# A change to a kernel

A Trainium2 kernel in Tile. Each change is traced through the code before it is run; then its result is given, and at the end why.

## The inputs

From the reference program:

~~~python
D_MODEL = 1024
BATCH = 1
SEQ = 1024
DEPTH = 1
HEAD_DIM = 64
A_HEADS = 4
A_VDIM = 2 * HEAD_DIM
B_HEADS = 8
B_KV_HEADS = 2
B_WINDOW = 128
C_HEADS = 8
C_KV_HEADS = 2
CMP_BLOCK = 32
CMP_STRIDE = 16
CMP_HIDDEN = 256
SEL_BLOCK = 64
N_SELECT = 16
C_WINDOW = 512
MIX_WIDTH = B_HEADS * HEAD_DIM
N_BRANCH = 3
D_FF = 4 * D_MODEL
NUM_BUCKETS = 32
MAX_DISTANCE = 128
TOTAL_HEADS = A_HEADS + B_HEADS + C_HEADS
Q_BLOCK = 128
SEL_Q_BLOCK = 64
NEG_INF = -1e30
FORCE_BONUS = 1e4
EPS = 1e-6
SPLIT_SIZES = (
    A_HEADS * 2 * HEAD_DIM,
    A_HEADS * 2 * HEAD_DIM,
    A_HEADS * A_VDIM,
    B_HEADS * HEAD_DIM,
    B_KV_HEADS * HEAD_DIM,
    B_KV_HEADS * HEAD_DIM,
    C_HEADS * HEAD_DIM,
    6 * C_KV_HEADS * HEAD_DIM,
    C_HEADS * 3,
    N_BRANCH * D_MODEL,
)
IN_COLS = sum(SPLIT_SIZES)
kernel_name = 'hybrid_gated_diffattn_swa_nsa'
_drawn_inputs = setup_inputs
def setup_inputs(seed: int = 0) -> dict:
    key = jax.random.key(seed)
    ks = jax.random.split(key, 17)
    def nrm(k, shape, scale):
        return jax.random.normal(k, shape, jnp.float32) * scale
    return {
        'x': nrm(ks[0], (BATCH, SEQ, D_MODEL), 1.0),
        'w_in': nrm(ks[1], (DEPTH, D_MODEL, IN_COLS), D_MODEL ** -0.5),
        'qk_gain': 1.0 + nrm(ks[2], (DEPTH, 8, HEAD_DIM), 0.1),
        'diff_lambda': nrm(ks[3], (DEPTH, 4, HEAD_DIM), 0.1),
        'diff_subln': 1.0 + nrm(ks[4], (DEPTH, A_VDIM), 0.1),
        'sinks': nrm(ks[5], (DEPTH, B_HEADS), 0.5),
        'cmp_pos': nrm(ks[6], (DEPTH, 2, CMP_BLOCK, HEAD_DIM), 0.5),
        'cmp_w1': nrm(ks[7], (DEPTH, 2, CMP_BLOCK * HEAD_DIM, CMP_HIDDEN), (CMP_BLOCK * HEAD_DIM) ** -0.5),
        'cmp_w2': nrm(ks[8], (DEPTH, 2, CMP_HIDDEN, HEAD_DIM), CMP_HIDDEN ** -0.5),
        'w_branch': nrm(ks[9], (DEPTH, N_BRANCH, MIX_WIDTH, D_MODEL), MIX_WIDTH ** -0.5),
        'w_out': nrm(ks[10], (DEPTH, D_MODEL, D_MODEL), D_MODEL ** -0.5),
        'norm_mix': 1.0 + nrm(ks[11], (DEPTH, D_MODEL), 0.1),
        'norm_mlp': 1.0 + nrm(ks[12], (DEPTH, D_MODEL), 0.1),
        'w_up': nrm(ks[13], (DEPTH, D_MODEL, D_FF), D_MODEL ** -0.5),
        'w_down': nrm(ks[14], (DEPTH, D_FF, D_MODEL), D_FF ** -0.5),
        'rel_bias': nrm(ks[15], (NUM_BUCKETS, TOTAL_HEADS), 0.5),
    }
def setup_inputs(seed=0):
    import zlib
    import numpy as np
    out = dict(_drawn_inputs(seed))
    spreads = {}
    factors = {'diff_lambda': 8.0, 'sinks': 8.0}
    for name, (base, spread) in spreads.items():
        noise = np.random.default_rng([zlib.crc32(name.encode()), seed]).standard_normal(out[name].shape)
        drawn = base * np.exp(spread * noise) if base else spread * noise
        out[name] = __import__('jax').numpy.asarray(drawn.astype(out[name].dtype))
    for name, factor in factors.items():
        out[name] = (out[name] * factor).astype(out[name].dtype)
    return out
~~~

## The kernel

This version passes the check below. Parts that the changes do not touch are left out, as marked.

~~~python
import math
import numpy as np
import concourse.bacc as bacc
import concourse.bass as bass
import concourse.tile as tile
from concourse import mybir
from concourse.bass_utils import run_bass_kernel_spmd
from concourse.masks import make_identity
F32 = mybir.dt.float32
F32R = mybir.dt.float32r
AF = mybir.ActivationFunctionType
ALU = mybir.AluOpType
AX = mybir.AxisListType
P = 128
S = 1024
D = 1024
NT = S // P
KT = D // P
HD = 64
EPS = 1e-6
BIG = 1e30
FF = 4096
NB = 3
LAM_INIT = 0.8 - 0.6 * math.exp(-0.0)
GELU_C = math.sqrt(2.0 / math.pi)
# ... lines 26 to 54 left out
PACE = (1.6, 1.4144, 1.156, 1.392, 1.45, 1.7)
GATES = (2, 2, 12, 1, 4, 2)
STEP = ((1.702, 0.1048), (2.2511, 0.078), (1.85, 0.078))
DIST = 2
WR = 4
WRC = 2
SLACK, AHEAD, URGENT = 1.91, 31, 155
class Kernel:
    def __init__(self, tc, a, stop=None, taps=None):
        self.tc, self.nc, self.a = tc, tc.nc, a
        self.taps = taps or {}
        self.n = 0
    def tap(self, name, src):
        if name in self.taps:
            self.nc.sync.dma_start(self.taps[name], src)
    def split(self, hi, lo, src, eng=None):
        nc = self.nc
        nc.scalar.activation(hi, src, AF.Copy)
        (eng or nc.vector).tensor_tensor(lo, src, hi.bitcast(F32), op=ALU.subtract)
    def weight(self, src, n, eng=None, pool=None, bufs=None, tag="w"):
        nc = self.nc
        pool = pool or self.wp
        rp, rn = self.raws.pop(0) if self.raws else (pool, self.wr_bufs)
        raw = rp.tile([P, self.w_n], F32, name="wr", tag="wr", bufs=rn)
        hi, lo = self.parts(pool, bufs, tag)
        self.last_load = nc.sync.dma_start(raw[:, 0:n], src).ins
        self.split(hi[:, 0:n], lo[:, 0:n], raw[:, 0:n], eng or nc.gpsimd)
        return hi, lo
    def parts(self, pool=None, bufs=None, tag="w"):
        pool = pool or self.wp
        if self.other is not None:
            self.turn += 1
            pool = self.other if self.turn % 2 else pool
        return [pool.tile([P, self.w_n], F32R, name=tag + x, tag=tag + x, bufs=bufs or self.w_bufs) for x in "hl"]
    def spare(self, k):
        return self.nc.vector if self.alone and k % 2 else self.nc.gpsimd
    def mm3(self, out, lh, ll, rh, rl, first, last, more=False):
        mm = self.nc.tensor.matmul
        mm(out, lh, rh, start=first, stop=False, skip_group_check=more)
        mm(out, lh, rl, start=False, stop=False, skip_group_check=more)
        mm(out, ll, rh, start=False, stop=last, skip_group_check=more)
    def rnorm(self, out, ss, n, width):
        nc = self.nc
        nc.vector.tensor_scalar(out, ss, 1.0 / n, EPS, op0=ALU.mult, op1=ALU.add)
        nc.gpsimd.tensor_tensor(out, out, self.nhalf[:, 0:width], op=ALU.pow)
    def norm_transpose(self, xt, gain, pool, psum, hh, hl, t):
        nc = self.nc
        xn = pool.tile([P, D], F32, name="xn", tag="xn", bufs=2)
        ss = pool.tile([P, 2], F32, name="ss", tag="ss", bufs=2)
# ... lines 104 to 106 left out
        def transposes():
            for half in range(2):
                ps = psum()
                for i in range(4):
                    k = half * 4 + i
                    nc.tensor.transpose(ps[:, i * P:(i + 1) * P], xn[:, k * P:(k + 1) * P], self.ident)
                v = ps.rearrange("p (k j) -> p k j", j=P)
                self.split(hh[:, half * 4:half * 4 + 4, t * P:(t + 1) * P],
                           hl[:, half * 4:half * 4 + 4, t * P:(t + 1) * P], v)
        return transposes
    def flush(self):
        if self.lag and self.turn - self.lag[0][0] >= 2:
            self.lag.pop(0)[1]()
# ... lines 120 to 132 left out
    def run(self):
        tc, nc, a = self.tc, self.nc, self.a
        PS = bass.MemoryType.PSUM
# ... lines 136 to 140 left out
        self.dram = tc.alloc_tile_pool(name="dram", bufs=1, space=bass.MemoryType.DRAM)
        cst = self.cst = tc.alloc_tile_pool(name="cst", bufs=1, side="left")
        ca = self.ca = tc.alloc_tile_pool(name="ca", bufs=1, side="left")
        kw = dict(bufs=1, reuse_waits="tile")
        hp = tc.alloc_tile_pool(name="hT", bufs=1, side="right")
        self.hh = hp.tile([P, KT, S], F32R, name="hh")
        self.hl = hp.tile([P, KT, S], F32R, name="hl")
        ps = tc.alloc_tile_pool(name="ps", bufs=1, space=PS)
        mm2 = lambda: ps.tile([P, 512], F32, name="mm", tag="mm", bufs=2)
        self.sc = lambda: ps.tile([P, 512], F32, name="sc", tag="sc", bufs=3)
        self.tr = lambda dt=F32: ps.tile([P, 512], dt, name="tr", tag="tr", bufs=2)
        self.ac = lambda: ps.tile([P, 256], F32, name="ac", tag="ac", bufs=1)
        self.sq = tc.alloc_tile_pool(name="sq", side="left", **kw)
        self.states = [tc.alloc_tile_pool(name=f"s{i}", side="left", **kw) for i in range(2)]
        self.st_n, self.tm_n = 7 * S, 768
        self.wp = self.rp = tc.alloc_tile_pool(name="wp", side="left", **kw)
        self.w_n, self.wr_bufs, self.w_bufs = 396, WR, 8
        self.od = self.dram.tile([12, P, S], F32, name="od")
        self.gd = self.dram.tile([24, P, S], F32, name="gd")
        self.yd = self.dram.tile([KT, P, S], F32, name="yd")
        self.next_gate = 0
        self.mm, self.alone, self.raws = self.sc, True, []
        with tc.tile_pool(name="p0", side="right", **kw) as p0:
            g = p0.tile([P, D], F32, name="g")
            xs, late = [], []
            def load(t):
                if t < NT:
                    xs.append(p0.tile([P, D], F32, name="x", tag="x", bufs=2))
                    nc.scalar.dma_start(xs[t], a["x"][t * P:(t + 1) * P, :])
            def norm(t):
                if t < NT:
                    late.append(self.norm_transpose(xs[t], g, p0, self.tr, self.hh, self.hl, t))
# ... lines 173 to 193 left out
        with tc.tile_pool(name="cp", side="right", **kw) as cp:
            w1 = self.states[0].tile([P, 7, 4, 256], F32, name="w1", tag="st", bufs=1)
# ... lines 196 to 202 left out
        self.at = tc.alloc_tile_pool(name="at", side="right", **kw)
# ... lines 204 to 224 left out
        self.wp = tc.alloc_tile_pool(name="wp", side="left", **kw)
        self.w_n, self.wr_bufs, self.w_bufs = 512, WRC, 4
        self.sq = self.rp = tc.alloc_tile_pool(name="sp", side="left", **kw)
        self.states = [self.sq]
        self.st_n, self.tm_n = 10368, 1024
        self.at = tc.alloc_tile_pool(name="at", side="right", **kw)
        self.cmask = self.at.tile([P, NT, 64], F32, name="cmask", tag="cmask", bufs=1)
# ... lines 232 to 253 left out
        ps = tc.alloc_tile_pool(name="ps2", bufs=1, space=PS)
        self.mm = lambda: ps.tile([P, 512], F32, name="mm", tag="mm", bufs=6)
        self.tr = lambda dt=F32: ps.tile([P, 512], dt, name="tr", tag="tr", bufs=2)
# ... lines 257 to 260 left out
    def idents(self):
        nc = self.nc
        self.ident = self.cst.tile([P, P], F32, name="ident")
        make_identity(nc, self.ident)
        self.identr = self.ca.tile([P, P], F32R, name="identr")
        nc.vector.tensor_copy(self.identr, self.ident)
        self.nhalf = self.cst.tile([P, 8], F32, name="nhalf")
        nc.vector.memset(self.nhalf, -0.5)
        self.gk = self.ca.tile([P, 3, HD], F32, name="gk")
        self.gsw = self.ca.tile([P, 2, HD], F32, name="gsw")
    def constants(self, tmp):
        nc, a, c = self.nc, self.a, self.ca
        ld = nc.sync.dma_start
        gains = tmp.tile([P, 8, HD], F32, name="gains")
# ... lines 275 to 281 left out
        dl = tmp.tile([P, 4, HD], F32, name="dl")
        ld(dl, a["diff_lambda"].broadcast_to([P, 4, HD]))
        pr = tmp.tile([P, 2, HD], F32, name="pr")
        nc.vector.tensor_tensor(pr, dl[:, 0:4:2, :], dl[:, 1:4:2, :], op=ALU.mult)
        ls = tmp.tile([P, 4], F32, name="ls")
        nc.vector.tensor_reduce(ls[:, 0:2], pr, axis=AX.X, op=ALU.add)
        nc.scalar.activation(ls[:, 2:4], ls[:, 0:2], AF.Exp)
        self.nlam = c.tile([P, 1], F32, name="nlam")
        stt(self.nlam, ls[:, 3:4], -LAM_INIT, ls[:, 2:3], op0=ALU.add, op1=ALU.subtract)
        self.subln = c.tile([P, 1], F32, name="subln")
        ld(self.subln, a["diff_subln"])
        nc.vector.tensor_scalar(self.subln, self.subln, 1.0 - LAM_INIT, None, op0=ALU.mult)
        self.sink = c.tile([P, 2, 8], F32, name="sink")
        ld(self.sink[:, 0, :], a["sinks"].broadcast_to([P, 8]))
        nc.vector.tensor_scalar(self.sink[:, 1, :], self.sink[:, 0, :], -1.0, None, op0=ALU.mult)
        self.wmask = c.tile([P, P], F32, name="wmask")
        ld(self.wmask, a["c_wmask"])
        self.cval = c.tile([P, 1], F32, name="cval")
        ld(self.cval, a["c_cval"])
        self.pos = c.tile([P, 2, 16], F32, name="pos")
        ld(self.pos, a["cmp_pos"])
        self.cgate = c.tile([P, NT, 24], F32, name="cgate")
        self.kct = c.tile([P, 2, P], F32R, name="kct")
        self.vct = c.tile([64, 2, P], F32R, name="vct")
    def bias_vectors(self, pool):
        nc, a = self.nc, self.a
        rb = pool.tile([32, 20], F32, name="rb")
        nc.sync.dma_start(rb, a["rel_bias"])
        oh = pool.tile([32, 2, 384], F32, name="oh")
        nc.sync.dma_start(oh, a["c_oh"])
        mk = pool.tile([20, 2, 384], F32, name="mk")
        nc.sync.dma_start(mk, a["c_mk"])
        bv = pool.tile([20, 2, 384], F32, name="bv")
# ... lines 315 to 318 left out
        self.bs = self.dram.tile([20, 2, 384], F32, name="bs")
        nc.sync.dma_start(self.bs, bv)
        self.bd = [self.dram.tile([4, P, 384], F32, name=f"bd{i}") for i in range(5)]
    def spread_bias(self, i):
        b = self.bs[4 * i, int(i in (1, 2))]
        src = bass.AP(tensor=b.tensor, offset=b.offset, ap=[[0, P], [768, 4], [1, 384]])
        with self.tc.issue_after(self.last_load):
            self.nc.sync.dma_start(self.bd[i].rearrange("h p j -> p h j"), src)
    def load_bias(self, heads):
        nc = self.nc
        self.bias = self.at.tile([P, 4, 256], F32, name="bias", tag="bias", bufs=1)
        for i, h in enumerate(heads):
            b = self.bd[h // 4][h % 4]
            src = bass.AP(tensor=b.tensor, offset=b.offset + 127, ap=[[383, P], [1, 256]])
            nc.sync.dma_start(self.bias[:, i, :], src)
    def compress_inputs(self, cp):
        nc, a = self.nc, self.a
        wk = [self.weight(a["wk"][k], 256, self.spare(k)) for k in range(KT)]
        z = [[cp.tile([P, 512], F32, name="z", tag="z", bufs=4) for _ in range(2)] for _ in range(2)]
# ... lines 338 to 353 left out
    def compress(self, cp, z, w1):
# ... lines 355 to 357 left out
        for kv in range(2):
            xf = cp.tile([P, 16, 2, 64], F32, name="xf", tag="xf", bufs=1)
# ... lines 360 to 367 left out
            xh = cp.tile([P, 16, P], F32R, name="xh", tag="xh", bufs=1)
            xl = cp.tile([P, 16, P], F32R, name="xl", tag="xl", bufs=1)
# ... lines 370 to 381 left out
            u = cp.tile([P, 256], F32, name="u", tag="u", bufs=1)
            v = cp.tile([P, 256], F32, name="v", tag="v", bufs=2)
# ... lines 384 to 390 left out
        for kv in range(2):
# ... lines 392 to 394 left out
            yh = cp.tile([P, 256], F32R, name="yh", tag="xh", bufs=1)
            yl = cp.tile([P, 256], F32R, name="yl", tag="xl", bufs=1)
# ... lines 397 to 403 left out
            if kv == 0:
                kn = cp.tile([P, 64], F32, name="kn")
                ss = cp.tile([P, 2], F32, name="ssc")
# ... lines 407 to 410 left out
                kd = cp.tile([P, 2, 2, 64], F32R, name="kd")
                kb = kn.unsqueeze(1).to_broadcast([P, 2, 64])
                self.split(kd[:, 0], kd[:, 1], kb)
            else:
                vr = cp.tile([64, 2, 64], F32, name="vr")
# ... lines 416 to 423 left out
    def project(self, w, n, vec, dst, after=None):
# ... lines 425 to 428 left out
        for t in range(NT):
# ... lines 430 to 438 left out
            raw = self.rp.tile([P, 512], F32, name="raw", tag="raw", bufs=2)
# ... lines 440 to 445 left out
    def heads_norm(self, raw, nq, nk, gain):
# ... lines 447 to 449 left out
        y = sp.tile([P, 6, HD], F32, name="y", tag="y", bufs=2)
        ss = sp.tile([P, 2, 8], F32, name="ssq", tag="ssq", bufs=2)
# ... lines 452 to 469 left out
            def group(b0=b0, m=b1 - b0, step=step):
                pt = self.tr(F32R)
                for i in range(m):
                    nc.tensor.transpose(pt[:, i * P:(i + 1) * P], tm[:, (b0 + i) * P:(b0 + i + 1) * P], self.identr)
                v = pt[:, 0:m * P].bitcast(F32).rearrange("p (n j) -> p n j", j=P)
                o = st[:, dst[b0]:dst[b0] + m * step].rearrange("p (n s) -> p n s", s=step)[:, :, t * P:t * P + P]
                if self.n % 2:
                    nc.scalar.activation(o, v, AF.Copy)
                else:
                    nc.vector.tensor_copy(o, v)
                self.n += 1
            self.lag.append((self.turn, group))
            b0 = b1
    def new_state(self):
        self.states.append(self.states.pop(0))
        return self.states[-1].tile([P, self.st_n], F32R, name="st", tag="st", bufs=1)
    def project_a(self, h):
# ... lines 487 to 494 left out
        def vec(t, raw):
            self.split(n["v"][:, t, 0, :], n["v"][:, t, 1, :], raw[:, 256:384], nc.gpsimd)
            y = self.heads_norm(raw, 2, 2, gain)
            tm = self.sq.tile([P, self.tm_n], F32R, name="tm", tag="tm", bufs=2)
            q4 = tm[:, 0:256].rearrange("p (x d) -> p x d", d=HD)
            self.split(q4[:, 0:4:3, :], q4[:, 1:3, :], y[:, 0:2, :])
            kd = tm[:, 256:512].rearrange("p (c x d) -> p c x d", x=2, d=HD)
            for c in range(2):
                nc.scalar.activation(kd[:, c], y[:, 2 + c:3 + c, :].to_broadcast([P, 2, HD]), AF.Copy)
            kl = tm[:, 512:640].rearrange("p (c d) -> p c d", d=HD)
            nc.vector.tensor_tensor(kl, y[:, 2:4, :], kd[:, :, 0, :].bitcast(F32), op=ALU.subtract)
            return tm
        return self.project(self.a["wa"][h], 384, vec, (st, [i * S for i in range(5)])), n
    def split_heads(self, tm, y, nq, nk):
        tq = tm[:, 0:nq * P].rearrange("p (n x d) -> p n x d", x=2, d=HD)
        self.split(tq[:, :, 0, :], tq[:, :, 1, :], y[:, 0:nq, :])
        tk = tm[:, nq * P:nq * P + nk * 256].rearrange("p (n x c d) -> p n x c d", x=2, c=2, d=HD)
        for i in range(nk):
            self.split(tk[:, i, 0], tk[:, i, 1], y[:, nq + i:nq + i + 1, :].to_broadcast([P, 2, HD]), self.nc.gpsimd)
    def project_b(self, g):
# ... lines 515 to 520 left out
        def vec(t, raw):
            self.split(v[:, t, 0:64], v[:, t, 64:128], raw[:, 320:384], nc.gpsimd)
            nc.scalar.activation(self.cgate[:, t, gs], raw[:, 384:396], AF.Exp, scale=-1.0)
            y = self.heads_norm(raw, 4, 1, self.gk[:, 1:2, :])
            tm = self.sq.tile([P, self.tm_n], F32R, name="tm", tag="tm", bufs=2)
            self.split_heads(tm, y, 4, 1)
            return tm
        def after():
            cg = self.cgate
            nc.vector.tensor_scalar(cg[:, :, gs], cg[:, :, gs], 1.0, None, op0=ALU.add)
            nc.vector.reciprocal(cg[:, :, gs], cg[:, :, gs])
            c0 = cg[:, 0, 12 * g:12 * g + 12:3]
            nc.vector.tensor_scalar(c0, c0, self.cval, None, op0=ALU.mult)
        return self.project(self.a["wb"][g], 396, vec, (st, [i * S for i in range(6)]), after), state
    def project_c(self, g):
# ... lines 536 to 550 left out
        def vec(t, raw):
            vv = raw[:, 384:512].rearrange("p (n d) -> p n d", d=HD)
            sv = st[:, ov:ov + 2 * S].rearrange("p (n t x d) -> p n t x d", n=2, x=2, d=HD)
            self.split(sv[:, :, t, 0, :], sv[:, :, t, 1, :], vv, nc.gpsimd)
            y = self.heads_norm(raw, 4, 2, self.gsw)
            tm = self.sq.tile([P, self.tm_n], F32R, name="tm", tag="tm", bufs=2)
            self.split_heads(tm, y, 4, 2)
            return tm
        dst = [i * S for i in range(4)] + [o + 64, o + 64 + w, ow, ow + S]
        return self.project(self.a["wc"][g], 512, vec, (st, dst)), state
    def pipeline(self, items, last=False):
        self.through = self.prev is None
        for w, it in enumerate(list(items) + ([None] if last else [])):
# ... lines 564 to 566 left out
            for x, g in enumerate(groups):
# ... lines 568 to 570 left out
                if g:
                    yield self.step(*g)
                self.through = self.through or w > 1 or (w == 1 and x > 0)
            if end:
                self.late.append([self.dist + 1, end[0]])
            self.prev = it
        if last:
            self.prev = None
            while self.pend or self.late:
                c, d = self.step(None, None)
                yield c, d + 1.0
    def step(self, tp, pv):
        c = 0.0
        if len(self.pend) >= self.dist or (tp is None and self.pend):
            c = self.pend.pop(0)()
        todo = [f for f in self.late if f[0] == 0]
        self.late = [[k - 1, f] for k, f in self.late if k]
        for _, f in todo:
            f()
        d = tp() if tp else 0.0
        if pv:
            self.pend.append(pv)
        return c + d, self.rate[0] * d + self.rate[1]
    def logits(self, ps, off, t, terms, k0, k1):
        for i, (q, k) in enumerate(terms):
            self.nc.tensor.matmul(ps[:, off:off + k1 - k0], q[:, t * P:(t + 1) * P], k[:, k0:k1],
                                  start=i == 0, stop=i == 1)
        return 2 * (k1 - k0) / 2400
    def far_min(self, m, i, ps, init=None, mask=None):
        nc = self.nc
        n = ps.shape[-1]
        d = 0.0
        if mask is not None:
            nc.vector.tensor_tensor_reduce(ps[:, 0:P], ps[:, 0:P], mask, 1.0, 3e38, ALU.add, ALU.min, m[:, 3:4])
            ps, init = ps[:, P:n], m[:, 3:4]
# ... lines 606 to 613 left out
    def near_min(self, m, ps, bias, init=3e38):
        n = ps.shape[-1]
        self.nc.vector.tensor_tensor_reduce(ps, ps, bias[:, 256 - n:256], 1.0, init, ALU.add, ALU.min, m[:, 0:1])
        return 0.13 + 1.04e-3 * n
    def prob(self, qb, n, kind=""):
        return self.at.tile([P, n], F32, name="p", tag=f"p{kind}{qb % 2}", bufs=2)
    def expo(self, p, ps, m, l):
        self.nc.scalar.activation(p, ps, AF.Exp, bias=m, scale=-1.0, accum_out=l)
    def pblocks(self, blocks):
        nc, at = self.nc, self.at
        ph = at.tile([P, 512], F32R, name="ph", tag="ph", bufs=self.dist)
        pl = at.tile([P, 512], F32R, name="pl", tag="pl", bufs=self.dist)
# ... lines 626 to 628 left out
        for o in range(0, used[-1] + (2 * P if used[-1] % (2 * P) == 0 else P), P):
            if o not in used:
                nc.gpsimd.memset(ph[0:rows, o:o + P].bitcast(F32), 0.0)
                nc.gpsimd.memset(pl[0:rows, o:o + P].bitcast(F32), 0.0)
# ... lines 633 to 639 left out
    def group(self, prow, qb, kts, vis, values):
        out = {}
        see = [[j for j in range(2) if vis(2 * qb + j, kt)] for kt in kts]
        order = sorted(range(len(kts)), key=lambda i: (see[i] == [0], see[i] != [1]))
        blocks = [(i, j, (2 * x + j) * P) for x, i in enumerate(order) for j in see[i]]
        def tp():
            out["p"] = self.pblocks([(prow(j, kts[i]), o) for i, j, o in blocks])
            return 0.11 * len(blocks)
        def pv():
            ph, pl = out["p"]
            c = 0.0
            for i in range(len(kts)):
                s = slice(order.index(i) * 256, order.index(i) * 256 + 256)
                c += values(i, ph[:, s], pl[:, s])
            return c
        return tp, pv
    def items_a(self, h, sta):
        nc, at = self.nc, self.at
        bias = self.bias[:, h, :]
        for qb in range(4):
            pq = [None, None]
            box = {}
            def far(c, mem, t):
                mem["far"] = ps = self.sc()
                m = mem["m"] = at.tile([P, 4], F32, name="m", tag="m", bufs=6)
                return self.logits(ps, 0, t, sta["logits"][c], 0, mem["n0"]), self.far_min(m, 1, ps[:, 0:mem["n0"]])
            def near(c, mem, own, t, j, qb=qb, pq=pq, box=box):
# ... lines 667 to 673 left out
                else:
                    m, init = at.tile([P, 4], F32, name="m", tag="m", bufs=6), None
# ... lines 676 to 681 left out
                if c == 0:
                    if j == 0:
                        box["eps"] = at.tile([P, 2], F32, name="eps", tag="eps", bufs=4)
                    own["l"] = at.tile([P, 2, 4], F32, name="l", tag="l", bufs=4)
                    own["p"] = [self.prob(qb, (2 * (qb | 2) + 2) * P), at.tile([P, S], F32, name="pb", tag="pb", bufs=1)]
# ... lines 687 to 714 left out
            def values(i, ph, pl, kt, qb=qb, box=box):
                if kt + i == 0:
                    box["ac"] = self.ac()
                self.mm3(box["ac"], sta["v"][:, kt + i, 0, :], sta["v"][:, kt + i, 1, :], ph, pl,
                         kt + i == 0, kt + i == 2 * qb + 1)
                if kt + i == 2 * qb + 1:
                    box["o"] = at.tile([P, 256], F32, name="o1", tag="o1", bufs=2)
                    with self.tc.high_priority(offset=self.urgent):
                        nc.scalar.activation(box["o"], box["ac"], AF.Copy)
                return 0.33
# ... lines 725 to 727 left out
            def by_token(box=box, qb=qb):
# ... lines 729 to 731 left out
                o2 = box["o2"] = at.tile([P, 2, P], F32, name="o2", tag="o2", bufs=2)
                nc.scalar.activation(o2, pt[:, 0:256].rearrange("p (j e) -> p j e", e=P), AF.Copy)
                ss = at.tile([P, 2, 2], F32, name="sso", tag="sso", bufs=2)
# ... lines 735 to 741 left out
            def by_feature(box, qb):
                pt = self.tr()
                for j in range(2):
                    nc.tensor.transpose(pt[:, j * P:(j + 1) * P], box["o2"][:, j, :], self.ident)
                o1 = at.tile([P, 256], F32, name="o1", tag="o1", bufs=2)
                nc.scalar.activation(o1, pt[:, 0:256], AF.Copy, scale=self.subln)
                nc.sync.dma_start(self.od[h, :, qb * 256:(qb + 1) * 256], o1)
            yield dict(rows=rows, groups=groups, end=[by_token])
    def head_values(self, box, dst, v, ph, pl, first, last):
# ... lines 751 to 756 left out
        if last:
            t = at.tile([64, 256], F32, name="ot", tag="o2", bufs=2)
            o = at.tile([64, 256], F32, name="ob", tag="o1", bufs=2)
            with self.tc.high_priority(offset=self.urgent):
                nc.scalar.activation(t, ac[64:128, :], AF.Copy)
                nc.vector.tensor_tensor(o, ac[0:64, :], t, op=ALU.add)
            nc.sync.dma_start(dst, o)
        return 0.22
    def items_b(self, g, sta):
        nc, at = self.nc, self.at
        bias = self.bias
        for qb, r0 in [(qb, r0) for qb in range(4) for r0 in (0, 2)]:
            pq = [None, None]
            hs = slice(4 * g + r0, 4 * g + r0 + 2)
            def row(j, qb=qb, r0=r0, hs=hs, pq=pq):
# ... lines 772 to 774 left out
                p = at.tile([P, 2, 256], F32, name="p", tag=f"p{r0 // 2}", bufs=2)
                l = at.tile([P, 3, 2], F32, name="lb", tag="lb", bufs=4)
                m = at.tile([P, 2], F32, name="mb", tag="mb", bufs=4)
# ... lines 778 to 799 left out
                def prow(j, kt, i=i, pq=pq):
                    p, k0 = pq[j]
                    return p[:, i, (kt - k0) * P:(kt - k0 + 1) * P]
# ... lines 803 to 805 left out
                    def values(i, ph, pl, grp=grp, kts=kts, box=box, dst=dst):
                        kt = grp[i]
                        return self.head_values(box, dst, sta["v"][:, kt, :], ph, pl, kt == kts[0], kt == kts[-1])
                    groups.append(self.group(prow, qb, grp, lambda t, kt: t - 1 <= kt <= t, values))
            yield dict(rows=rows, groups=groups, end=[])
    def items_c(self, g, sta):
        nc, at = self.nc, self.at
        bias4 = self.bias
        for r in range(4):
            for qb in range(4):
# ... lines 816 to 819 left out
                def sel_far(j, mem, qb=qb, r=r):
                    t = 2 * qb + j
                    ps = mem["sf"] = self.sc()
                    lead = 64 if t < 7 else 0
                    n0 = mem["n0"] = min(512 - lead, (t - 1) * P)
                    cost = self.logits(ps, 0, t, sta["sel"][r], 64 - lead, 64 + n0)
                    d = self.compressed(mem, ps[:, 0:64], t) if lead else 0.0
                    mem["sf"] = ps = ps[:, lead:lead + n0]
                    return cost, d + self.far_min(mem["m"][:, 1, :], 1, ps)
# ... lines 829 to 850 left out
                def win_far(j, mem, qb=qb, r=r):
                    t = 2 * qb + j
                    ps = self.sc()
                    cost = self.logits(ps, 0, t, sta["win"][r], (t - 4) * P, (t - 1) * P)
                    d = 0.0
                    if t == 7:
                        cost += self.logits(ps, 384, t, sta["sel"][r], 0, 64)
                        d = self.compressed(mem, ps[:, 384:448], t)
                    mem["wf"] = ps = ps[:, 0:384]
                    return cost, d + self.far_min(mem["m"][:, 2, :], 1, ps, mask=self.wmask)
                def win_near(j, mem, qb=qb, r=r, bias=bias, hd=hd, rows=rows):
# ... lines 862 to 888 left out
                    return cost, d + 0.55 + 0.52e-3 * (n + nw)
                steps = []
                for j in range(2):
                    mem = {}
                    fs = [sel_far, sel_near, win_far, win_near]
                    fs = fs if 2 * qb + j > 3 else fs[0:2] + fs[3:] if 2 * qb + j == 3 else fs[1::2]
                    for i, f in enumerate(fs):
                        def one(f=f, j=j, mem=mem, i=i):
                            if i == 0:
                                mem["l"] = at.tile([P, 2, 4], F32, name="lc", tag="lc", bufs=4)
                                mem["m"] = at.tile([P, 3, 4], F32, name="mc", tag="mc", bufs=6)
                            return f(j, mem)
                        steps.append(one)
                dst = self.od[8 + 2 * g + r // 2, (r % 2) * 64:(r % 2) * 64 + 64, qb * 256:(qb + 1) * 256]
                hv = lambda v, ph, pl, first, last, dst=dst, box=box: self.head_values(
                    box, dst, v, ph, pl, first, last)
                blk = {}
                def tp_c(rows=rows, blk=blk):
                    blk["p"] = self.pblocks([(rows[j][0], j * P) for j in range(2)])
                    return 0.22
                def pv_c(blk=blk, hv=hv):
                    ph, pl = blk["p"]
                    return hv(self.vct[:, g, :], ph[0:64, 0:256], pl[0:64, 0:256], True, False)
# ... lines 912 to 917 left out
                for kt in range(max(2 * qb - 4, 0), 2 * qb + 2, 2):
                    groups.append(self.group(
                        lambda j, kt, rows=rows: rows[j][2][:, (kt - rows[j][3]) * P:(kt - rows[j][3] + 1) * P],
                        qb, (kt, kt + 1), lambda t, kt: t - 4 <= kt <= t,
                        lambda i, ph, pl, kt=kt, hv=hv, qb=qb: hv(sta["vw"][:, kt + i, :], ph, pl, False,
                                                                  kt + i == 2 * qb + 1)))
                yield dict(rows=steps, groups=groups, end=[])
    def compressed(self, mem, ps, t):
        nc = self.nc
        p = mem["c"] = self.at.tile([P, 64], F32, name="pc", tag="pc", bufs=4)
        m, l = mem["m"], mem["l"]
        nc.vector.tensor_tensor_reduce(ps, ps, self.cmask[:, t, :], 1.0, 3e38, ALU.add, ALU.min, m[:, 0, 0:1])
        self.expo(p, ps, m[:, 0, 0:1], l[:, 0, 0:1])
        return 0.14
    def gates(self, n):
# ... lines 933 to 936 left out
        for f in range(f0, f0 + n):
            ws = [self.weight(self.a["wg"][f, :, k * P:min(k + kc, KT) * P], min(kc, KT - k) * P)
                  for k in range(0, KT, kc)]
            for half in range(2):
                ps = self.mm()
                hs = slice(half * 512, half * 512 + 512)
                for k in range(KT):
                    s = slice((k % kc) * P, (k % kc) * P + P)
                    w = ws[k // kc]
                    self.mm3(ps, w[0][:, s], w[1][:, s], self.hh[:, k, hs], self.hl[:, k, hs], k == 0, k == KT - 1)
                    if k % 2 and k > 1:
                        self.flush()
                    yield 0.65
                self.turn += 1
                o = self.rp.tile([P, 512], F32, name="go", tag="raw", bufs=2)
                with self.tc.high_priority(offset=self.urgent):
                    nc.scalar.activation(o, ps, AF.Tanh, scale=0.5)
                nc.sync.dma_start(self.gd[f, :, hs], o)
    def operand(self, src, s, hi, lo):
        raw = self.wp.tile([P, 512], F32, name="wr", tag="wr", bufs=self.wr_bufs)
        self.nc.sync.dma_start(raw, src[:, s])
        self.split(hi, lo, raw)
    def gate(self, pool, tag, bufs, n, d, s):
        nc = self.nc
        g = pool.tile([P, 512], F32, name="g", tag=tag, bufs=bufs)
        nc.sync.dma_start(g, self.gd[n * KT + d, :, s])
        return g
    def branch(self, n, d, oh, ol, w):
        ps = self.mm()
        for k in range(4):
            ks = slice(k * P, k * P + P)
            self.mm3(ps, w[0][:, ks], w[1][:, ks], oh[k], ol[k], k == 0, k == 3)
        return ps
    def first_branch(self):
        nc = self.nc
        for half, n, m in ((0, GATES[3], GATES[4]), (1, GATES[5], 24 - sum(GATES))):
# ... lines 973 to 978 left out
            for d in range(KT):
# ... lines 980 to 982 left out
                with self.tc.high_priority(offset=self.urgent):
                    nc.vector.scalar_tensor_tensor(g, g, 1.0, ps, op0=ALU.add, op1=ALU.mult)
                nc.sync.dma_start(self.yd[d, :, s], g)
                yield 2.6
    def merge_and_mlp(self):
# ... lines 988 to 990 left out
        mp = tc.alloc_tile_pool(name="mp", side="left", **kw)
        mh = mp.tile([P, KT, S], F32R, name="mh")
        ml = mp.tile([P, KT, S], F32R, name="ml")
        pre = tc.alloc_tile_pool(name="pre", side="right", **kw)
        self.wp = pre
        self.w_n, self.wr_bufs, self.w_bufs = 512, 3, 3
        with (tc.tile_pool(name="bb", side="right", **kw) as bb, tc.tile_pool(name="br", side="right", **kw) as br,
              tc.tile_pool(name="bl", side="left", **kw) as bl, tc.tile_pool(name="bg", side="left", **kw) as bg,
              tc.tile_pool(name="wx", side="left", **kw) as wx):
            self.other = wx
            ob = [[bb.tile([P, S], F32R, name=f"ob{i}{x}") for x in range(2)] for i in range(4)]
            oc = [None, None]
            y = [None, None]
            for half, pool in ((0, br), (1, bl)):
                y[half] = pool.tile([P, KT, 512], F32, name="y")
                oc[half] = [[pool.tile([P, 512], F32R, name=f"oc{i}{x}") for x in range(2)] for i in range(4)]
# ... lines 1007 to 1034 left out
    ORDER = (1, 6, 5, 2, 7, 4, 3)
    ASIDE = {1: "11", 2: "12", 3: "s4", 4: "22", 5: "s1", 6: "s2", 7: "s3"}
    BSIDE = {1: "11", 2: "21", 3: "22", 4: "t4", 5: "t1", 6: "t2", 7: "t3"}
    def sums(self, raw, new, side, eng):
        made = {}
        sub, add = ALU.subtract, ALU.add
        rules = dict(s1=("21", "22", add), s2=("s1", "11", sub), s3=("11", "21", sub), s4=("12", "s2", sub),
                     t1=("12", "11", sub), t2=("22", "t1", sub), t3=("22", "12", sub), t4=("21", "t2", sub))
        def get(name):
            if name not in made:
                if name in rules:
                    x, y, op = rules[name]
                    x, y = get(x), get(y)
                    made[name] = new(name)
                    eng.tensor_tensor(made[name], x, y, op=op)
                else:
                    made[name] = raw(name)
            return made[name]
        return get
    def tail(self, mp, mh, ml, halves, pre):
        tc, nc, a = self.tc, self.nc, self.a
        kw = dict(bufs=1, reuse_waits="tile")
        H = FF // P // 2
        xd = self.dram.tile([NT, P, D], F32, name="xd")
        ud = [[self.dram.tile([P, 512], F32, name=f"ud{p}_{i}") for i in range(8)] for p in range(H)]
        tf = tc.alloc_tile_pool(name="tf", side="left", **kw)
        th = {n: [tf.tile([P, 4, 512], F32R, name=f"{n}{x}") for x in range(2)] for n in ("t2", "t3", "t4")}
        xp = tc.alloc_tile_pool(name="xp", side="left", **kw)
        wps = [tc.alloc_tile_pool(name=f"wo{i}", side="right", **kw) for i in range(2)]
        wo = [[wps[k // 4].tile([P, D], F32R, name=f"wo{k}{x}") for x in range(2)] for k in range(KT)]
        for k in range(KT):
            r = xp.tile([P, D], F32, name="x1", tag="x1", bufs=2)
            nc.sync.dma_start(r, a["wo"][k])
            for s in halves:
                self.split(wo[k][0][:, s], wo[k][1][:, s], r[:, s], nc.vector if k % 2 else nc.gpsimd)
        g = xp.tile([P, D], F32, name="g2")
        nc.scalar.dma_start(g, a["norm_mlp"].broadcast_to([P, D]))
        def norm(t, x1):
            xn = xp.tile([P, D], F32, name="xn", tag="xn", bufs=1)
            ss = xp.tile([P, 2], F32, name="ss", tag="ss", bufs=2)
            nc.scalar.activation(xn, x1, AF.Square, accum_out=ss[:, 0:1])
            self.rnorm(ss[:, 1:2], ss[:, 0:1], D, 1)
            nc.vector.scalar_tensor_tensor(xn, x1, ss[:, 1:2], g, op0=ALU.mult, op1=ALU.mult)
            def operands():
                j = t % 4
                ts = slice(t * P, t * P + P)
                js = slice(j * P, j * P + P)
                wide = lambda v: v.rearrange("p (k j) -> p k j", j=P)
                ps = []
                for half in range(2):
                    ps.append(self.tr())
                    for i in range(4):
                        k = half * 4 + i
                        nc.tensor.transpose(ps[half][:, i * P:(i + 1) * P], xn[:, k * P:(k + 1) * P], self.ident)
                if t < 4:
                    for half in range(2):
                        r = xp.tile([P, 512], F32, name="rb", tag=f"rb{half}", bufs=2)
                        self.first[j, half] = r
                        nc.scalar.activation(r, ps[half], AF.Copy)
                        ks = slice(half * 4, half * 4 + 4)
                        self.split(mh[:, ks, ts], ml[:, ks, ts], wide(ps[half]))
                    return
                b11, b21 = [self.first.pop((j, half)) for half in range(2)]
                t1, t2 = [xp.tile([P, 512], F32, name="tt", tag="tt", bufs=2) for _ in range(2)]
                sub = lambda o, x, y: nc.vector.tensor_tensor(o, x, y, op=ALU.subtract)
                sub(t1, ps[0], b11)
                sub(t2, ps[1], t1)
                self.split(mh[:, 4:8, ts], ml[:, 4:8, ts], wide(ps[1]))
                self.split(th["t2"][0][:, :, js], th["t2"][1][:, :, js], wide(t2))
                self.split(mh[:, 0:4, ts], ml[:, 0:4, ts], wide(t1), nc.gpsimd)
                sub(b11, t2, b11)
                self.split(th["t3"][0][:, :, js], th["t3"][1][:, :, js], wide(b11), nc.gpsimd)
                last["sum"] = nc.vector.tensor_tensor(b21, b21, t2, op=ALU.subtract).ins
                self.split(th["t4"][0][:, :, js], th["t4"][1][:, :, js], wide(b21))
            return operands
        self.first = {}
        last = {}
        HEAD = 4
        late = []
        for t in (0, 4, 1, 5, 2, 3, 6, 7):
            ts = slice(t * P, t * P + P)
            x1 = xp.tile([P, D], F32, name="x1", tag="x1", bufs=2)
            nc.scalar.dma_start(x1, a["x"][ts, :])
            for s in halves:
                ps = self.mm()
                for k in range(KT):
                    self.mm3(ps, mh[:, k, ts], ml[:, k, ts], wo[k][0][:, s], wo[k][1][:, s], k == 0, k == KT - 1)
                nc.vector.tensor_tensor(x1[:, s], x1[:, s], ps, op=ALU.add)
            nc.sync.dma_start(xd[t], x1)
            while late:
                late.pop()()
            late.append(norm(t, x1))
        lo, hi = slice(0, 512), slice(512, 1024)
        moving = {"11": (mh, ml, 0, lo), "21": (mh, ml, 4, lo), "22": (mh, ml, 4, hi), "t1": (mh, ml, 0, hi)}
        for n in th:
            moving[n] = (*th[n], 0, lo)
        main = more = None
        count = dict(f=0, r=0)
        def form():
            count["f"] += 1
            pool, bufs = (pre, 3) if main is None or count["f"] % 11 < 3 else (main, 8)
            return [pool.tile([P, 512], F32R, name=f"w{x}", tag=f"w{x}", bufs=bufs) for x in "hl"]
        def raw(src):
            count["r"] += 1
            pool, bufs = (pre, 3) if main is None or count["r"] % 7 < 3 else (main, 4)
            r = pool.tile([P, 512], F32, name="wr", tag="wr", bufs=bufs)
            last["raw"] = nc.sync.dma_start(r, src).ins
            return r
        def temp(tag="u"):
            pool, bufs = dict(u=(more, 12), v=(more, 4), s=(main, 5), e=(main, HEAD))[tag]
            return pool.tile([P, 512], F32, name=tag, tag=tag, bufs=bufs)
        def splitted(src, eng):
            f = form()
            self.split(*f, src, eng)
            return f
        class Pair:
            pass
        def up_pair(p):
# ... lines 1153 to 1156 left out
            o.n = 0
            def product(i, chain=None, again=False):
                name = self.ASIDE[i]
                w = splitted(wu(name) if again else get(name), nc.gpsimd)
                bh, bl, k0, s = moving[self.BSIDE[i]]
                ps = o.ps[i] = o.ps[chain] if chain else self.mm()
                for k in range(4):
                    ks = slice(k * P, k * P + P)
                    self.mm3(ps, w[0][:, ks], w[1][:, ks], bh[:, k0 + k, s], bl[:, k0 + k, s],
                             k == 0 and not chain, k == 3, bool(chain))
            def after(i):
                if i == 1:
                    o.e1 = temp("e")
                    nc.scalar.activation(o.e1, o.ps[1], AF.Copy)
                elif i == 6:
                    o.u2 = temp()
                    nc.vector.tensor_tensor(o.u2, o.ps[6], o.e1, op=ALU.add)
                elif i == 2:
                    o.c11 = act(o.ps[2])
                elif i == 7:
                    u3 = o.u3 = temp()
                    nc.vector.tensor_tensor(u3, o.ps[7], o.e1, op=ALU.add)
                    c = temp()
                    nc.vector.tensor_tensor(c, o.ps[5], u3, op=ALU.add)
                    o.c22 = act(c)
                elif i == 4:
                    nc.vector.tensor_tensor(o.u3, o.ps[4], o.u3, op=ALU.add)
                    o.c21 = act(o.u3)
                elif i == 3:
                    nc.vector.tensor_tensor(o.u2, o.ps[3], o.u2, op=ALU.add)
                    o.c12 = act(o.u2)
                    store()
            def act(c):
                u = temp()
                nc.scalar.activation(u, c, AF.Relu)
                nc.scalar.activation(u, u, AF.Square)
                return u
            def store():
                blocks = {"11": o.c11, "12": o.c21, "21": o.c12, "22": o.c22}
                get = self.sums(lambda n: blocks[n], lambda n: temp(), "s", nc.vector)
                for i in self.ORDER:
                    nc.sync.dma_start(ud[p][i], get(self.ASIDE[i]))
            o.product, o.after = product, after
            return o
        def up(o, todo):
            for i in todo:
                o.product(i, {2: 1, 7: 6, 3: 5}.get(i))
                o.after(i)
# ... lines 1205 to 1208 left out
        main = tc.alloc_tile_pool(name="main", side="right", **kw)
        pairs[0].after(1)
        for i in range(1, HEAD):
            pairs[i].product(1, None, True)
            pairs[i].after(1)
            if i == 1:
                late.pop()()
        for o in pairs:
            o.product(2, 1, True)
        xp.release()
        more = tc.alloc_tile_pool(name="more", side="right", **kw)
        for o in pairs:
            o.after(2)
        for o in pairs:
            with tc.issue_after(last["sum"]):
                up(o, [i for i in self.ORDER if i not in (1, 2)])
        for p in range(HEAD, H):
            up(up_pair(p), self.ORDER)
        tf.release()
        mp.release()
        acc = tc.alloc_tile_pool(name="acc", side="left", **kw)
        x1 = [acc.tile([P, D], F32, name=f"x1{t}") for t in range(NT)]
        place = {1: ((0, lo),), 2: ((0, lo),), 6: ((0, hi),), 7: ((4, lo), (4, hi)), 4: ((4, lo),), 5: ((4, hi),),
                 3: ((0, hi),)}
        done = {2: (0, lo), 4: (4, lo), 5: (4, hi), 3: (0, hi)}
        G = 4
        order = (1, 2, 6, 7, 4, 5, 3)
        banks = 0
        def bank():
            nonlocal banks
            banks += 1
            return self.mm() if (banks - 1) % 8 < 6 else self.tr()
        def down_raw(src):
            count["d"] = count.get("d", 0) + 1
            if (count["d"] - 1) % 21 < 7:
                return raw(src)
            r = acc.tile([P, 512], F32, name="wr", tag="wr", bufs=14)
            nc.sync.dma_start(r, src)
            return r
        def down_form():
            count["g"] = count.get("g", 0) + 1
            if (count["g"] - 1) % 15 < 11:
                return form()
            return [acc.tile([P, 512], F32R, name=f"w{x}", tag=f"w{x}", bufs=4) for x in "hl"]
        def down_split(src, eng):
            f = down_form()
            self.split(*f, src, eng)
            return f
        kept = dict(t1="u", t2="u", t3="s", t4="e")
        for b in range(0, H, G):
# ... lines 1259 to 1263 left out
            for i in order:
                forms = []
                for q in range(G):
                    if b == 0 and i == 1:
                        u = temp("v")
                    else:
                        u = acc.tile([P, 512], F32, name="u", tag="u", bufs=10)
                    nc.sync.dma_start(u, ud[b + q][i])
                    forms.append((down_split(u, nc.vector), down_split(gets[q](self.BSIDE[i]), nc.gpsimd)))
                if b == 0 and i in (1, 2, 6):
                    for t in range(4):
                        if i == 1:
                            nc.sync.dma_start(x1[t][:, lo], xd[t][:, lo])
                        elif i == 2:
                            nc.sync.dma_start(x1[t][:, hi], xd[t][:, hi])
                        else:
                            nc.sync.dma_start(x1[4 + t], xd[4 + t])
                chain = {6: 1, 7: 6, 3: 5}.get(i)
                held = {} if i == 1 else held
                held[i] = held[chain] if chain else [bank() for _ in range(4)]
                for j in range(4):
                    ps = held[i][j]
                    js = slice(j * P, j * P + P)
                    for q in range(G):
                        (uh, ul), (wh, wl) = forms[q]
                        self.mm3(ps, uh[:, js], ul[:, js], wh, wl, q == 0 and not chain, q == G - 1, bool(chain))
                    for t, s in place[i]:
                        nc.vector.tensor_tensor(x1[t + j][:, s], x1[t + j][:, s], ps, op=ALU.add)
                    if final and i in done:
                        t, s = done[i]
                        nc.sync.dma_start(a["out"][(t + j) * P:(t + j + 1) * P, s], x1[t + j][:, s])
        acc.release()
        more.release()
# ... lines 1297 to 1335 left out
def build(arrays, taps=None):
    nc = bacc.Bacc("TRN2", target_bir_lowering=False, num_devices=1, dynamic_dma_scratch_size=256)
    a = {n: nc.dram_tensor(n, v.shape, mybir.dt.from_np(v.dtype), kind="ExternalInput").ap()
         for n, v in arrays.items()}
    a["out"] = nc.dram_tensor("out", (S, D), F32, kind="ExternalOutput").ap()
    t = {n: nc.dram_tensor(n, s, F32, kind="ExternalOutput").ap() for n, s in (taps or {}).items()}
    with tile.TileContext(nc, schedule_with_timeline_sim=True) as tc, tc.manual_schedule(engines={mybir.EngineType.PE}):
        Kernel(tc, a, taps=t).run()
    return nc
def kernel(**inputs):
    arrays = layouts(inputs)
    nc = build(arrays)
    r = run_bass_kernel_spmd(nc, [arrays], core_ids=[0])
    return r.results[0]["out"].reshape(1, S, D)
~~~

## The check

Each version is built for the chip and then run in the instruction-level simulator with its race detector on. The run must end, and the outputs must be finite and agree with the reference within bounds. A version can fail by a data race, a semaphore race, a deadlock, NaN or inf, wrong values, a read of memory that it has not written, or a refusal by the build. The simulator fills memory that was never written with NaN and refuses most reads of bytes that still belong to an earlier tile. Tile gives a tile its slot at its first write; tiles of one tag take their slots in the order in which the code first writes them, while other ready work may be reordered; a deadlock over slots is found when the kernel is built.

## Change 1, to the kernel above

~~~diff
--- before.py
+++ after.py
@@ -1270,23 +1270,27 @@
                         u = acc.tile([P, 512], F32, name="u", tag="u", bufs=10)
                     nc.sync.dma_start(u, ud[b + q][i])
                     forms.append((down_split(u, nc.vector), down_split(gets[q](self.BSIDE[i]), nc.gpsimd)))
-                if b == 0 and i in (1, 2, 6):
+                if b == 0 and i in (2, 6, 7):
                     for t in range(4):
-                        if i == 1:
+                        if i == 2:
                             nc.sync.dma_start(x1[t][:, lo], xd[t][:, lo])
-                        elif i == 2:
+                        elif i == 6:
                             nc.sync.dma_start(x1[t][:, hi], xd[t][:, hi])
                         else:
                             nc.sync.dma_start(x1[4 + t], xd[4 + t])
                 chain = {6: 1, 7: 6, 3: 5}.get(i)
                 held = {} if i == 1 else held
                 held[i] = held[chain] if chain else [bank() for _ in range(4)]
-                for j in range(4):
+                steps = [(j, q) for j in range(4) for q in range(G)]
+                if b == 0 and i in (1, 2):
+                    steps.sort(key=lambda x: x[1])
+                for j, q in steps:
                     ps = held[i][j]
                     js = slice(j * P, j * P + P)
-                    for q in range(G):
-                        (uh, ul), (wh, wl) = forms[q]
-                        self.mm3(ps, uh[:, js], ul[:, js], wh, wl, q == 0 and not chain, q == G - 1, bool(chain))
+                    (uh, ul), (wh, wl) = forms[q]
+                    self.mm3(ps, uh[:, js], ul[:, js], wh, wl, q == 0 and not chain, q == G - 1, bool(chain))
+                    if q < G - 1:
+                        continue
                     for t, s in place[i]:
                         nc.vector.tensor_tensor(x1[t + j][:, s], x1[t + j][:, s], ps, op=ALU.add)
                     if final and i in done:
~~~

### Trace

1. The diff, in order.
 - Hunk 1a: `if b == 0 and i in (1, 2, 6)` becomes `(2, 6, 7)`. It moves the DMA loads of the eight `x1` tiles ([128, 1024] F32, pool `acc`) from `xd`.
 - Hunk 1b: `xd[t][:, lo]` now loads at i = 2, `xd[t][:, hi]` at i = 6, and the whole of `xd[4 + t]` at i = 7 (the else arm).
 - Hunk 1c: the nested j, q loops become a list `steps` of 16 pairs. For b = 0 and i in (1, 2) it is sorted by q, so q is outermost. This touches the four banks in `held[i]` and the forms `forms[q]`.
 - Hunk 1d: `if q < G - 1: continue` guards the adds into `x1` and the output DMA.
 - No tag, bufs count, shape or pool changes.

2. Step order by hand for i = 2, b = 0. `steps` starts as (0,0),(0,1),(0,2),(0,3),(1,0)...(3,3). Python's sort is stable, so keyed on q it becomes (0,0),(1,0),(2,0),(3,0),(0,1)...(3,3). The last four are (0,3),(1,3),(2,3),(3,3). The guard passes only q = 3, so each j reaches the adds once, after its four `mm3` calls. For every (b, i) other than b = 0 with i in (1, 2) the list is unsorted: j = 0 with q = 0..3, then j = 1, exactly the old order. `ps` and `js` are set from j on each trip, and after the `continue` the add uses the same trip's j and ps. That closes the indexing.

3. Do interleaved accumulation groups harm each other? For i = 1, `chain` is None, so `held[1] = [bank() for _ in range(4)]`. With `banks` 1..4, all satisfy `(banks - 1) % 8 < 6` and come from `self.mm()`, four tiles [128, 512] F32. Each is 2048 bytes per partition, one full bank. Calls 5 and 6 for i = 2 are also `mm`, and calls 7 and 8 are `tr`. The demand is 6 mm and 2 tr, which equals bufs 6 and 2. The PSUM page of the Trainium skill says a `first_mm` matmul clears the bits only of its own 2 KiB bank over the quadrants it writes. Groups open in four different banks therefore do not clear one another. `start` is set at q = 0 for each j once, and `stop` at q = 3. Closed.

4. PE order and forms. PE is scheduled manually, in written order. For i = 1 the order is now q = 0 on four banks, then q = 1, and so on. `forms` is filled in q order before the loop, eight forms per i, all made before the first matmul is written. Previously the j = 0 trip already needed q = 3's forms, while q = 0's forms were still read at j = 3. Now the last reader of `forms[0]` is (3, 0), the fourth step, so forms come free earlier and none is held longer. Could a slot cycle arise? The allocations are written in the same order, and a later form's wait is on an earlier reader only. Nothing new points backwards. Closed.

5. Now the moved loads, against their readers. `order = (1, 2, 6, 7, 4, 5, 3)`, and
 `place = {1: ((0, lo),), 2: ((0, lo),), 6: ((0, hi),), 7: ((4, lo), (4, hi)), ...}`.
 - i = 7: `x1[4 + t]` is loaded for t = 0..3 in both halves, then the adds to `x1[4 + j]` lo and hi follow. The load comes ahead of its use.
 - i = 6: `x1[t][:, hi]` is loaded, then added to. Also ahead.
 - i = 2: `x1[t][:, lo]` is loaded, then added to. Ahead within this trip.
 - i = 4, 5 and 3 touch (4, lo), (4, hi) and (0, hi), all loaded by then.

6. The remaining one is i = 1, b = 0. Is `x1[j][:, lo]` written before its add? `place[1]` is `((0, lo),)`, so at step (0, 3) the line
 `nc.vector.tensor_tensor(x1[t + j][:, s], x1[t + j][:, s], ps, op=ALU.add)`
 reads `x1[0][:, 0:512]` as an input. `x1` is made by `acc.tile([P, D], F32, name=f"x1{t}")` just above the loop, and the printed lines between give it no write. The condition `i in (2, 6, 7)` is false at i = 1, so no DMA is written before the add. The only writer from `xd` comes in the next trip of `i`.

7. Might a left-out line fill it? Lines 1259 to 1263 open each b trip, and the names used afterwards from there are `gets` and `final`. They are not visible and nothing is assumed about them. The printed loads, which formerly served exactly this add at i = 1, are the initialisation that the printed code shows.

8. Could the scheduler hoist the i = 2 load ahead of the add? Both touch `x1[0][:, lo]`. The add reads and writes it and is written first; the DMA writes it and is written later. Tile's dependency tracking orders the later write after the earlier access. The load therefore cannot supply the add, and there is no race between them either.

9. What does the add read? `acc` is allocated on the left side after `tf.release()` and `mp.release()`, so its bytes lie in space that held `mh`, `ml` and the th forms, or in space never written. For `x1[0]` the first write is the add itself, which takes the slot in the same instruction that reads it. Its input is thus either the NaN fill or bytes that belong to an earlier tile. Both are an uninitialised read. The same occurs for j = 1, 2 and 3.

10. What follows if the read were let through? At i = 2 the DMA overwrites `x1[t][:, lo]` with the `xd` row, erasing both the garbage and product 1 of the b = 0 block. The b = 0 adds that remain leave out product 1 for token tiles 0..3, columns 0..511. The result would be finite but wrong, and it would appear later than the read.

11. Operand legality: the add keeps one PSUM input, `ps`, and one SBUF input, both F32, on VectorE, which the PSUM page of the Trainium skill permits (at most one PSUM tensor input). No added instruction has a new operand form. No space grows.

12. Weighing. The reordered matmuls (steps 2 to 4) hold up. The moved load leaves the i = 1 add without a prior writer on every schedule. That read is met first, with lost product 1 values only behind it. The forecast is a stop on a read of memory not written for this tile.

Verdict before the run: it reads memory that it has not written, or goes out of bounds (chance of passing: 3 in 100).

### Result

The version read memory that it had not written, or went out of bounds.

~~~text
RuntimeError: Attempt to read data for sbuf tensor x10_18999 (id: 3045) accessed memory that's potentially conflicting with
  - mh_14551 (line 992, 
~~~

## Trying a fix

Step 6 found it, and step 9 the stale bytes: `x10_18999` is `x1[0]`, whose i = 1 add reads bytes of `mh_14551`, allocated at line 992; the message is cut there. The `lo` halves must be loaded at i = 1; the later `hi` and `x1[4 + t]` loads can stay.

~~~diff
--- before.py
+++ after.py
@@ -1271,7 +1271,7 @@
                     nc.sync.dma_start(u, ud[b + q][i])
                     forms.append((down_split(u, nc.vector), down_split(gets[q](self.BSIDE[i]), nc.gpsimd)))
-                if b == 0 and i in (2, 6, 7):
+                if b == 0 and i in (1, 6, 7):
                     for t in range(4):
-                        if i == 2:
+                        if i == 1:
                             nc.sync.dma_start(x1[t][:, lo], xd[t][:, lo])
                         elif i == 6:
~~~

All four `lo` loads now precede the i = 1 adds, so those adds have a writer and nothing later overwrites product 1. The `hi` loads at i = 6 and whole-tile loads at i = 7 also precede their readers. No count or space total grows. The four interleaved groups use separate banks. The remaining risk is a slot wait formed by the later first writes of `x1[4]` to `x1[7]` among reused bytes, which seems small. Chance of passing: 90 in 100.

The patched version passed the check.

The run confirms that loading the `lo` halves at i = 1 cures the fault; the patched version was not run on a chip. Given up is only the deferral of those four loads: the `hi` loads at i = 6, the `x1[4 + t]` loads at i = 7 and the q-outermost order at i = 1 and 2 stay. The kept parts passed together, none was tested alone. The printed code shows no other place to mend.

## Why change 1 failed

The deciding rule is stated in the check: most reads of bytes that still belong to an earlier tile are refused, this add's among them. The order of load and add comes from the code. Before the change, `if i == 1:` wrote the `lo` loads ahead of the first adds.

A chip would be harmed too (not run). The add would take stale bytes, and the load at i = 2, ordered after it, would replace the sum, so product 1 of block b = 0 would be lost from token tiles 0 to 3, columns 0 to 511.

The trace in hindsight. Step 6 decided it by setting `place[1]` against the new condition. Steps 8 and 9 excluded rescue by reordering and named `mh` among the former owners of the bytes, as the message confirms. Step 7 could not see lines 1259 to 1263, and the forecast needed them not to fill `x1`; the refused read of `x1[0]` bears that out. The second harm of step 10, the overwrite at i = 2, is absent from the patched version, because its `lo` load precedes the first add. That version keeps the interleaved matmul order, so its pass agrees with what steps 2 to 4 closed.

To carry over. When the initial load of an in-place accumulator is moved to a later trip of a loop, list every trip that adds into each slice and check that the load is still written before the first of them.
